# A change to a kernel

A Trainium2 kernel in raw Bass. Each change is traced through the code before it is run; then its result is given, and at the end why.

## The inputs

From the reference program:

~~~python
D_MODEL = 1024
BATCH = 1
SEQ = 512
DEPTH = 1
DEC_BATCH = 1
DEC_SEQ = 256
PAST_LEN = 128
A_HEADS = 4
A_HD = 64
A_VD = 2 * A_HD
A_ROT = A_HD // 4
A_THETA = 500000.0
Q_BLOCK = 128
R_HEADS = 4
R_DK = 64
R_DV = 2 * R_DK
R_CHUNK = 128
R_THETA = 10000.0
N_GROUPS = 4
EXPERTS_PER_GROUP = 8
N_EXPERTS = N_GROUPS * EXPERTS_PER_GROUP
TOP_K = 2
D_EXPERT = 512
EXPERT_BLOCK = 256
EPS = 1e-6
A_QK_W = A_HEADS * 2 * A_HD
A_V_W = A_HEADS * A_VD
R_QK_W = R_HEADS * R_DK
R_V_W = R_HEADS * R_DV
IN_WIDTHS = (A_QK_W, A_QK_W, A_V_W, R_QK_W, R_QK_W, R_V_W, R_V_W, D_MODEL, D_MODEL)
D_IN = sum(IN_WIDTHS)
kernel_name = 'hybrid_diffattn_retention_hmoe'
_drawn_inputs = setup_inputs
def setup_inputs(seed: int = 0) -> dict:
    key = jax.random.key(seed)
    ks = jax.random.split(key, 24)
    f32 = jnp.float32
    def nrm(k, shape, scale):
        return jax.random.normal(k, shape, f32) * scale
    base_decay = jnp.log(-jnp.log1p(-(2.0 ** (-5.0 - jnp.arange(R_HEADS, dtype=f32)))))
    return {
        'x_prompt': nrm(ks[0], (BATCH, SEQ, D_MODEL), 1.0),
        'x_sample': nrm(ks[1], (DEC_BATCH, DEC_SEQ, D_MODEL), 1.0),
        'attn_norm_g': 1.0 + nrm(ks[2], (DEPTH, D_MODEL), 0.02),
        'w_in': nrm(ks[3], (DEPTH, D_MODEL, D_IN), D_MODEL ** -0.5),
        'lam_q1': nrm(ks[4], (DEPTH, A_HD), 0.1),
        'lam_k1': nrm(ks[5], (DEPTH, A_HD), 0.1),
        'lam_q2': nrm(ks[6], (DEPTH, A_HD), 0.1),
        'lam_k2': nrm(ks[7], (DEPTH, A_HD), 0.1),
        'subln_g': 1.0 + nrm(ks[8], (DEPTH, A_VD), 0.02),
        'ret_decay_f': base_decay[None, :] + nrm(ks[9], (DEPTH, R_HEADS), 0.05),
        'ret_decay_b': base_decay[None, :] + nrm(ks[10], (DEPTH, R_HEADS), 0.05),
        'w_pa': nrm(ks[11], (DEPTH, A_V_W, D_MODEL), A_V_W ** -0.5),
        'w_pb': nrm(ks[12], (DEPTH, R_V_W, D_MODEL), R_V_W ** -0.5),
        'w_out': nrm(ks[13], (DEPTH, D_MODEL, D_MODEL), D_MODEL ** -0.5),
        'ffn_norm_g': 1.0 + nrm(ks[14], (DEPTH, D_MODEL), 0.02),
        'w_rg': nrm(ks[15], (DEPTH, D_MODEL, N_GROUPS), D_MODEL ** -0.5),
        'b_rg': nrm(ks[16], (DEPTH, N_GROUPS), 0.01),
        'w_re': nrm(ks[17], (DEPTH, N_GROUPS, D_MODEL, EXPERTS_PER_GROUP), D_MODEL ** -0.5),
        'b_re': nrm(ks[18], (DEPTH, N_GROUPS, EXPERTS_PER_GROUP), 0.01),
        'w1': nrm(ks[19], (DEPTH, N_EXPERTS, D_MODEL, D_EXPERT), D_MODEL ** -0.5),
        'w3': nrm(ks[20], (DEPTH, N_EXPERTS, D_MODEL, D_EXPERT), D_MODEL ** -0.5),
        'w2': nrm(ks[21], (DEPTH, N_EXPERTS, D_EXPERT, D_MODEL), D_EXPERT ** -0.5),
        'final_norm_g': 1.0 + nrm(ks[22], (D_MODEL,), 0.02),
    }
def setup_inputs(seed=0):
    import zlib
    import numpy as np
    out = dict(_drawn_inputs(seed))
    spreads = {}
    factors = {'subln_g': 2.948,
     'b_rg': 15.713,
     'b_re': 7.74,
     'final_norm_g': 22.544,
     'ffn_norm_g': 2.703}
    for name, (base, spread) in spreads.items():
        noise = np.random.default_rng([zlib.crc32(name.encode()), seed]).standard_normal(out[name].shape)
        drawn = base * np.exp(spread * noise) if base else spread * noise
        out[name] = jnp.asarray(drawn.astype(out[name].dtype))
    for name, factor in factors.items():
        out[name] = (out[name] * factor).astype(out[name].dtype)
    return out
~~~

## The kernel

This version passes the check below. Parts that the changes do not touch are left out, as marked.

~~~python
from contextlib import ExitStack
import concourse.bass as bass
from concourse import mybir
F32 = mybir.dt.float32
F32R = mybir.dt.float32r
I32 = mybir.dt.int32
U32 = mybir.dt.uint32
ALU = mybir.AluOpType
ACT = mybir.ActivationFunctionType
AX = mybir.AxisListType
P = 128
D = 1024
KC = D // P
SEQS = (512, 256)
T = sum(SEQS)
NT = T // P
H = 4
HD = 64
VD = 128
D_IN = 5120
NCH = D_IN // 512
C_Q, C_V, C_R, C_VR, C_GR, C_GA, C_GB = 0, 1024, 1536, 2048, 2560, 3072, 4096
NG, EPG = 4, 8
NE = NG * EPG
FF = 512
CAP = 64
MAXB = T // CAP
NOV = (2 * T) // (CAP + 1)
NB = NE + NOV
CODES = 1024
RING = 3
EW = 12288
EPS = 1e-6
LAM_INIT = 0.8 - 0.6
KB = 1024
RELW = 7 * P
PIECE = 2048
RAWS = 6
HLS = 4
ZP = 2 * NCH
PP = 8
PRE = ZP + PP
P_HI = (3, 0, 1, 2)
P_LO = (0, 1, 2, 3)
# ... lines 45 to 51 left out
NCST = _n
# ... lines 53 to 55 left out
    def put(name, v):
        a, b = _c[name]
        t[:, a:b] = v
# ... lines 59 to 79 left out
def hybrid_layer(nc, A):
    ctx = ExitStack()
    base = (nc.sbuf_base + 63) // 64 * 64
    RAW_O, HL_O, D_O, E_O = 0, 48 * KB, 112 * KB, 160 * KB
    def at(name, off, shape, dt=F32):
        return nc.alloc_sbuf_tensor_at(name, shape, dt, offset=base + off)
# ... lines 86 to 95 left out
    CST_O = E_O
    cst = at("cst", CST_O, [P, NCST])
    W_O = CST_O + (NCST * 4 + 63) // 64 * 64
    off = [W_O]
    def small(name, shape, dt=F32):
        n = 4
        for s in shape[1:]:
            n *= s
        t = at(name, off[0], shape, dt)
        off[0] += (n + 31) // 32 * 32
        return t
# ... lines 107 to 129 left out
    F_O = off[0]
    FREE = 212800 - F_O
# ... lines 132 to 182 left out
    REL_O = CST_O + _c["rel"][0] * 4
# ... lines 184 to 197 left out
    ps = [ctx.enter_context(nc.psum_tensor(f"ps{i}", [P, 512], F32)) for i in range(8)]
    def C(name):
        a, b = _c[name]
        return cst[:, a:b]
    ident = C("ident")
    z_d = nc.dram_tensor("z_scratch", [T, D_IN], F32, kind="Internal").ap()
    xn_d = nc.dram_tensor("xn_scratch", [T, 2, D], F32, kind="Internal").ap()
    xn_halves = xn_d.rearrange("t k (h n) -> (t k h) n", h=2)
    x2_d = nc.dram_tensor("x2_scratch", [T, D], F32, kind="Internal").ap()
    y_d = nc.dram_tensor("y_scratch", [T, 2, D], F32, kind="Internal").ap()
    y_halves = y_d.rearrange("t k (h n) -> (t k h) n", h=2)
    def sem(name):
        return ctx.enter_context(nc.semaphore(name))
    with ctx:
        s_cst = sem("s_cst")
        s_par = sem("s_par")
        s_x = [sem(f"s_xt{t}") for t in range(NT)]
        s_raw = [sem(f"s_raw{s}") for s in range(RAWS)]
        s_hi = sem("s_hi")
        s_lo = sem("s_lo")
        s_pe = sem("s_pe")
        s_sq = sem("s_sq")
        s_dv = sem("s_dv")
        s_rstd1 = sem("s_rstd1")
        s_xs = sem("s_xs")
        s_nT = sem("s_nT")
        s_nth = sem("s_nth")
        s_ntc = sem("s_ntc")
        s_ntl = sem("s_ntl")
        s_zmm = sem("s_zmm")
        s_zev = sem("s_zev")
        s_zst = [sem(f"s_zst{s}") for s in range(4)]
        s_zlq = [sem(f"s_zlq{s}") for s in range(2)]
        s_zlv = [sem(f"s_zlv{s}") for s in range(2)]
        s_decay = sem("s_decay")
        s_lame = sem("s_lame")
        s_warg = sem("s_warg")
        s_wexp = sem("s_wexp")
        s_gsub = sem("s_gsub")
        s_rotv = sem("s_rotv")
        s_rotp = sem("s_rotp")
        s_pl = sem("s_pl")
        s_osq = sem("s_osq")
        s_sg = sem("s_sg")
        s_silu = sem("s_silu")
        s_rstd2 = sem("s_rstd2")
        s_ony = sem("s_ony")
        s_qT = sem("s_qT")
        s_qTc = sem("s_qTc")
        s_sc = sem("s_sc")
        s_sc0 = sem("s_sc0")
        s_mx = sem("s_mx")
        s_ex = sem("s_ex")
        s_a = sem("s_a")
        s_aT = sem("s_aT")
        s_aTc = sem("s_aTc")
        s_o = sem("s_o")
        s_oc = sem("s_oc")
        s_rs = sem("s_rs")
        s_rm = sem("s_rm")
        s_ry = sem("s_ry")
        s_ryc = sem("s_ryc")
        s_on = sem("s_on")
        s_oT = sem("s_oT")
        s_oTh = sem("s_oTh")
        s_oTl = sem("s_oTl")
        s_gl = [sem(f"s_gl{s}") for s in range(2)]
        s_gs = sem("s_gs")
        s_pm = sem("s_pm")
        s_mgd = sem("s_mgd")
        s_mT = sem("s_mT")
        s_mTh = sem("s_mTh")
        s_mTl = sem("s_mTl")
        s_xr = sem("s_xr")
        s_w = sem("s_w")
        s_x2 = sem("s_x2")
        s_x2s = [sem(f"s_x2s{s}") for s in range(3)]
        s_x2l = sem("s_x2l")
        s_rp = sem("s_rp")
        s_wrg = sem("s_wrg")
        s_ini = sem("s_ini")
        s_sq2 = sem("s_sq2")
        s_rr = sem("s_rr")
        s_rst = [sem(f"s_rst{s}") for s in range(2)]
        s_rTm = sem("s_rTm")
        s_rTc = sem("s_rTc")
        s_lg = sem("s_lg")
        s_rx = sem("s_rx")
        s_re = sem("s_re")
        s_Ab = sem("s_Ab")
        s_rk = sem("s_rk")
        s_bc = sem("s_bc")
        s_br = sem("s_br")
        s_tb = sem("s_tb")
        s_tbm = sem("s_tbm")
        s_ic = sem("s_ic")
        s_nb = sem("s_nb")
        s_sgm = sem("s_sgm")
        s_w1 = [sem(f"s_w1{s}") for s in range(RING)]
        s_w3 = [sem(f"s_w3{s}") for s in range(RING)]
        s_w2 = [sem(f"s_w2{s}") for s in range(RING)]
        s_c13 = sem("s_c13")
        s_cw2 = sem("s_cw2")
        s_ga = sem("s_ga")
        s_gb = sem("s_gb")
        s_gc = sem("s_gc")
        s_gx = sem("s_gx")
        s_idx = sem("s_idx")
        s_tx = sem("s_tx")
        s_xt = sem("s_xt")
        s_13 = sem("s_13")
        s_sge = sem("s_sge")
        s_hm = sem("s_hm")
        s_hh = sem("s_hh")
        s_hT = sem("s_hT")
        s_hTc = sem("s_hTc")
        s_y = sem("s_y")
        s_yc = sem("s_yc")
        s_ys = sem("s_ys")
        s_md = sem("s_md")
        s_zr = sem("s_zr")
        s_is = sem("s_is")
        s_ids = sem("s_ids")
        s_g1 = [sem(f"s_g1{t}") for t in range(NT)]
        s_c2 = sem("s_c2")
        s_sq3 = sem("s_sq3")
        s_yl = sem("s_yl")
        s_gf = sem("s_gf")
        s_out = sem("s_out")
        block = ctx.enter_context(nc.Block())
        x_tiles = [A["x_prompt"][0, t * P:(t + 1) * P, :] for t in range(4)] + \
                  [A["x_sample"][0, t * P:(t + 1) * P, :] for t in range(2)]
        o_tiles = [A["y_prompt"][0, t * P:(t + 1) * P, :] for t in range(4)] + \
                  [A["y_sample"][0, t * P:(t + 1) * P, :] for t in range(2)]
        w_in = A["w_in"][0].rearrange("(p c) n -> p c n", c=KC)
        w_out = A["w_out"][0].rearrange("(p c) n -> p c n", c=KC)
        w_pab = [A[n][0].rearrange("(h p) n -> p h n", p=P) for n in ("w_pa", "w_pb")]
        e_w = [A[n][0].rearrange("e (h p c) f -> e p h (c f)", h=2, p=P) for n in ("w1", "w3", "w2")]
        O_BANK = ((2, 3, 2, 3), (5, 7, 4, 6))
        def expert_of(eng, b):
            return eng.value_load(served[0:1, bass.ds(b, 1)], min_val=0, max_val=NE)
        SEQ_T0 = (0, 4)
        SEQ_NT = (4, 2)
        ITS = [(s, h, qt) for s in range(2) for h in range(H) for qt in range(SEQ_NT[s])]
        def rotary(eng, link, v, half, cs, sn, tmp):
            groups = v.shape[1]
            x1, x2_ = v[:, :, 0:half], v[:, :, half:2 * half]
            cb, sb = (a.unsqueeze(1).to_broadcast([P, groups, half]) for a in (cs, sn))
            r = [tmp[:, k, :].rearrange("p (g d) -> p g d", d=half) for k in range(4)]
            eng.tensor_tensor(r[0], x1, cb, ALU.mult)
            eng.tensor_tensor(r[1], x2_, sb, ALU.mult)
            eng.tensor_tensor(r[2], x2_, cb, ALU.mult)
            link(eng.tensor_tensor(r[3], x1, sb, ALU.mult))
            eng.tensor_tensor(x1, r[0], r[1], ALU.subtract)
            link(eng.tensor_tensor(x2_, r[2], r[3], ALU.add))
        @block.sync
        def _(sp):
            for t in range(2):
                sp.dma_start(xin[:, t, :], x_tiles[t]).then_inc(s_x[t], 16)
            sp.dma_start(cst[:, :], A["consts"]).then_inc(s_cst, 16)
            sp.dma_start(gn1[:, :], A["attn_norm_g"][0].rearrange("(p c) -> p c", c=KC)).then_inc(s_par, 16)
            sp.dma_start(gsub[:, :], A["subln_g"][0].rearrange("(p c) -> p c", c=1)).then_inc(s_par, 16)
            sp.dma_start(decay[:, 0:4], A["ret_decay_f"].partition_broadcast(P)[:, 0, :]).then_inc(s_par, 16)
            sp.dma_start(decay[:, 4:8], A["ret_decay_b"].partition_broadcast(P)[:, 0, :]).then_inc(s_par, 16)
            for k, n in enumerate(("lam_q1", "lam_k1", "lam_q2", "lam_k2")):
                sp.dma_start(lamr[:, k, :], A[n].partition_broadcast(P)[:, 0, :]).then_inc(s_par, 16)
            def z_piece(i, j):
                c = bass.ds(i * 1024 + (j // 2) * 512, 512)
                sp.dma_start(raw[j][:, :].rearrange("p (c n) -> p c n", n=512),
                             w_in[:, 4 * (j % 2):4 * (j % 2) + 4, c]).then_inc(s_raw[j], 16)
            z_piece(0, 0)
            for t in range(2, NT):
                sp.dma_start(xin[:, t, :], x_tiles[t]).then_inc(s_x[t], 16)
                if t == 3:
                    z_piece(0, 1)
            z_piece(0, 2)
            z_piece(0, 3)
            def z_pieces(i):
                for j in range(4):
                    sp.wait_ge(s_lo, 4 * i + (j - 3))
                    z_piece(i, j)
            with sp.Fori(1, NCH // 2 - 1) as i:
                z_pieces(i)
            def z_rows(s, dst, c0, n, done):
                t0, nt = SEQ_T0[s], SEQ_NT[s]
                rows = z_d[t0 * P:(t0 + nt) * P, :].rearrange("(t p) n -> p t n", p=P)
                sp.dma_start(dst[s][:, :, :], rows[:, :, c0:c0 + n]).then_inc(done[s], 16)
            for k in range(4):
                sp.wait_ge(s_zst[k], 16 * 6 * NT // 4)
            z_rows(0, zqk, C_Q, 1024, s_zlq)
            z_rows(0, zr, C_R, 512, s_zlq)
            z_pieces(NCH // 2 - 1)
            sp.wait_ge(s_zmm, NCH * NT)
            z_rows(0, zv, C_V, 512, s_zlv)
            z_rows(0, zvr, C_VR, 512, s_zlv)
            z_rows(0, zgr, C_GR, 512, s_zlv)
            sp.wait_ge(s_lo, ZP)
            z_rows(1, zqk, C_Q, 1024, s_zlq)
            z_rows(1, zr, C_R, 512, s_zlq)
            z_rows(1, zv, C_V, 512, s_zlv)
            z_rows(1, zvr, C_VR, 512, s_zlv)
            z_rows(1, zgr, C_GR, 512, s_zlv)
            def p_piece(p):
                slot = (3 + p) % RAWS
                dst = raw[slot][:, :].rearrange("p (c n) -> p c n", n=512)
                if p < 4:
                    src = w_pab[p % 2][:, :, (p // 2) * 512:(p // 2) * 512 + 512]
                else:
                    q = p - 4
                    src = w_out[:, 4 * (q % 2):4 * (q % 2) + 4, (q // 2) * 512:(q // 2) * 512 + 512]
                sp.dma_start(dst, src).then_inc(s_raw[slot], 16)
            def gate_half(k):
                m, t = k // NT, k % NT
                if k >= 2:
                    sp.wait_ge(s_mgd, k - 1)
                rows = z_d[t * P:(t + 1) * P, C_GA:C_GA + 2 * D].rearrange("p (b n) -> p b n", b=2)
                sp.dma_start(gat[k % 2][:, :, :], rows[:, :, m * 512:(m + 1) * 512]).then_inc(s_gl[k % 2], 16)
# ... lines 415 to 442 left out
            def weight(x, slot, k, done):
                c = slot * EW + k * 2 * PIECE
                sp.dma_start(rawe[:, c:c + 2 * PIECE].rearrange("p (h n) -> p h n", h=2),
                             e_w[k][bass.ds(x, 1)][0]).then_inc(done[slot], 16)
            def expert(p, x, slot=None):
                held = not isinstance(p, int) or p >= RING
                slot = p % RING if slot is None else slot
                if held:
                    sp.wait_ge(s_c13, 2 * p - (2 * RING - 2))
                weight(x, slot, 0, s_w1)
                weight(x, slot, 1, s_w3)
                if held:
                    sp.wait_ge(s_cw2, p - (RING - 1))
                weight(x, slot, 2, s_w2)
            def x2_out(t):
                sp.dma_start(x2_d[t * P:(t + 1) * P, :], x2[t % 3][:, :]).then_inc(s_x2s[t % 3], 16)
# ... lines 459 to 477 left out
            with sp.Fori(0, 2) as i:
                for q in range(12):
                    expert(12 * i + (8 + q), 3 * i + (EPG * (q % NG) + 2 + q // NG), (8 + q) % RING)
            sp.wait_ge(s_c13, 2 * NE - 4)
            sp.wait_ge(s_cw2, NE - 2)
            for s in range(3):
# ... lines 484 to 494 left out
        def _(pe):
            def split_mm(out, ah, al, bh, bl, first, last):
                pe.matmul(out, ah, bh, start=first, stop=False)
                pe.matmul(out, ah, bl, start=False, stop=False)
                return pe.matmul(out, al, bh, start=False, stop=last)
# ... lines 500 to 540 left out
            def to_columns(s):
                for g in range(12):
                    G = 12 * s + g
# ... lines 544 to 551 left out
            def outputs_to_columns(s, b, h):
                O = 8 * s + 4 * b + h
# ... lines 554 to 569 left out
            def attend(s, i0):
                nt = SEQ_NT[s]
                S = nt * P
# ... lines 573 to 586 left out
                def ret_scores(n):
                    _, h, kt = ITS[n]
                    rows = slice((h % 2) * HD, (h % 2 + 1) * HD)
                    if n >= 1:
                        pe.wait_ge(s_rm, n)
                    pe.matmul(ps[6][:, 0:S], rqkT[rows, 1, h // 2, kt * P:(kt + 1) * P],
                              rqkT[rows, 0, h // 2, 0:S], start=True, stop=True).then_inc(s_rs, 1)
# ... lines 594 to 652 left out
                    pe.wait_ge(s_oTl, 16)
                if n >= 4:
                    pe.wait_ge(s_pm, n - 3)
                if t == 0:
                    pe.wait_ge(s_lo, ZP + m + 1)
                for h in range(H):
                    mm = split_mm(ps[n % 4][:, :], oTh[m % 2][:, h, t * P:(t + 1) * P],
                                  oTl[m % 2][:, h, t * P:(t + 1) * P], whi[P_HI[m]][:, h * 512:(h + 1) * 512],
                                  wlo[P_LO[m]][:, h * 512:(h + 1) * 512], h == 0, h == H - 1)
                mm.then_inc(s_gs, 1)
            def merged_to_columns(t):
                pe.wait_ge(s_mgd, NT + t + 1)
                for j in range(2):
                    n = 2 * t + j
                    if n >= 2:
                        pe.wait_ge(s_mTl, n - 1)
                    for c in range(4):
                        mm = pe.transpose(ps[4 + n % 2][:, c * P:(c + 1) * P], mg[:, t, 4 * j + c::KC], ident)
                    mm.then_inc(s_mT, 1)
            def route_columns(t):
                pe.wait_ge(s_x2, 2 * t + 2)
                if t >= 1:
                    pe.wait_ge(s_rTc, 2 * t)
                for j in range(2):
                    for c in range(4):
                        mm = pe.transpose(ps[j][:, c * P:(c + 1) * P], x2[t % 3][:, 4 * j + c::KC], ident)
                    mm.then_inc(s_rTm, 1)
            def logits(t):
                pe.wait_ge(s_rTc, 2 * t + 2)
                if t == 0:
                    pe.wait_ge(s_wrg, 1)
                if t >= 1:
                    pe.wait_ge(s_rx, t)
                for c in range(KC):
                    mm = pe.matmul(ps[2][:, 0:NG + NE], rT[:, c, :], wrt[:, c, :],
                                   start=(c == 0), stop=(c == KC - 1))
                mm.then_inc(s_lg, 1)
            merged_to_columns(0)
            for t in range(NT):
                if t + 1 < NT:
                    merged_to_columns(t + 1)
                pe.wait_ge(s_mTl, 2 * t + 2)
                for n in range(2):
                    if t >= 1:
                        pe.wait_ge(s_x2, 2 * t + n - 1)
                    for j in range(2):
                        p = 2 * n + j
                        if t == 0:
                            pe.wait_ge(s_lo, ZP + 4 + p + 1)
                        for k in range(4):
                            c = 4 * j + k
                            mm = split_mm(ps[6 + n][:, :], mTh[t % 2][:, c, :], mTl[t % 2][:, c, :],
                                          whi[P_HI[p]][:, k * 512:(k + 1) * 512],
                                          wlo[P_LO[p]][:, k * 512:(k + 1) * 512],
                                          c == 0, c == KC - 1)
                        if t == NT - 1 and j == 0:
                            mm.then_inc(s_pe, 1)
                        if t >= 1 and n == 1 and j == 0:
                            logits(t - 1)
                    mm.then_inc(s_w, 1)
                    if t >= 1 and n == 0:
                        route_columns(t - 1)
            route_columns(NT - 1)
            picked = Ab[:, :, :].rearrange("p t e -> p (t e)")
            def count(a, b, first, last):
                pe.matmul(ps[3][:, a * NE:b * NE], C("tri"), picked[:, a * NE:b * NE],
                          start=first, stop=False, skip_group_check=True)
                for u in range(1, NT + 1 - a):
                    w = min(b, NT + 1 - u)
                    mm = pe.matmul(ps[3][:, (a + u) * NE:(w + u) * NE], C("ones"), picked[:, a * NE:w * NE],
                                   start=False, stop=(last and u == NT - a), skip_group_check=True)
                return mm
            pe.wait_ge(s_Ab, 1)
            count(0, NT - 2, True, False)
            logits(NT - 1)
            pe.wait_ge(s_Ab, 2)
            count(NT - 2, NT, False, True).then_inc(s_rk, 1)
            for q in range(2 * NT):
                pe.wait_ge(s_tb, q + 1)
                pe.matmul(ps[4][:, 0:NB + 1], Rt[:, q % NT, :], Bt[:, q, :],
                          start=(q == 0), stop=(q == 2 * NT - 1)).then_inc(s_tbm, 1)
                if q == NT + 2:
                    pe.wait_ge(s_bc, 1)
                    pe.matmul(ps[5][0:1, 0:P], bcol[:, 0:1], ident, start=True, stop=True).then_inc(s_br, 1)
            pe.wait_ge(s_nb, 1)
            nb = pe.value_load(nbi[0:1, 0:1], min_val=NE, max_val=NB)
            def rows_to_columns(b):
                pe.wait_ge(s_gx, 16 * b + 16)
                for c in range(4):
                    mm = pe.transpose(ps[2][:, c * P:(c + 1) * P], xg[:, c::4], ident)
                mm.then_inc(s_tx, 1)
            def up(b):
                pe.wait_ge(s_xt, b + 1)
                for h in range(2):
                    pe.wait_ge((s_ga, s_gb)[h], b + 1)
                    for c in range(4):
                        for u in range(2):
                            mm = pe.matmul(ps[0][u * CAP:(u + 1) * CAP, :], xT[:, c, h * CAP:(h + 1) * CAP],
                                           cur13[h][:, :, c * 512 + u * 256:c * 512 + u * 256 + 256],
                                           start=(h == 0 and c == 0), stop=(h == 1 and c == 3))
                mm.then_inc(s_13, 1)
            def hidden_to_columns(b):
                pe.wait_ge(s_hh, b + 2)
                for k in range(2):
                    mm = pe.transpose(ps[1][:, k * P:(k + 1) * P], hh[:, k::2], ident)
                mm.then_inc(s_hT, 1)
            LAST_W2 = (NE - 1) % RING * EW + 4 * PIECE
            def down(b, last=False):
                pe.wait_ge(s_hTc, b + 1)
                if last:
                    pe.wait_ge(s_w2[(NE - 1) % RING], 16 * (NE // RING + 1))
                else:
                    pe.wait_ge(s_gc, b + 1)
                pe.wait_ge(s_yc, b + 1)
                for h in range(2):
                    for k in range(2):
                        for u in range(2):
                            c = h * PIECE + k * D + u * 512
                            w2 = rawe[:, LAST_W2 + c:LAST_W2 + c + 512] if last else cur2[:, c:c + 512]
                            mm = pe.matmul(ps[6][u * CAP:(u + 1) * CAP, :], hT[:, k, h * CAP:(h + 1) * CAP],
                                           w2, start=(h == 0 and k == 0), stop=(h == 1 and k == 1))
                mm.then_inc(s_y, 1)
            rows_to_columns(0)
            up(0)
            rows_to_columns(1)
            hidden_to_columns(0)
            with pe.Fori(1, nb) as b:
                up(b)
                rows_to_columns(b + 1)
                down(b - 1)
                hidden_to_columns(b)
            down(nb - 1, last=True)
        @block.scalar
        def _(act):
            def hi_piece(slot_raw, use, slot, freed=None):
                act.wait_ge(s_raw[slot_raw], 16 * use)
                if freed is not None:
                    act.wait_ge(*freed)
                act.activation(ehi[slot][:, :], raw[slot_raw][:, :], ACT.Copy).then_inc(s_hi, 1)
            act.wait_ge(s_lame, 1)
            act.activation(lamv[:, 2:4], lamv[:, 0:2], ACT.Exp).then_inc(s_lame, 1)
            act.activation(decay[:, :], decay[:, :], ACT.Exp).then_inc(s_decay, 1)
            def square_row(t):
                act.wait_ge(s_x[t], 16)
                if t:
                    act.wait_ge(s_sq, t - 1)
                act.activation(sqx[0][:, :], xin[:, t, :], ACT.Square, accum_out=ssq[:, t:t + 1]).then_inc(s_sq, 1)
            def scale_row(t):
                act.mul(xin[:, t, :], xin[:, t, :], rstd[:, t:t + 1]).then_inc(s_xs, 1)
            def input_hi(t):
                for n in (2 * t, 2 * t + 1):
                    act.wait_ge(s_ntc, n + 1)
                    act.activation(xTh[:, 4 * (n % 2):4 * (n % 2) + 4, t * P:(t + 1) * P],
                                   junk[:, (n % 2) * 512:(n % 2 + 1) * 512].rearrange("p (c k) -> p c k", k=P),
                                   ACT.Copy).then_inc(s_nth, 1)
            square_row(0)
            act.wait_ge(s_rstd1, 1)
            scale_row(0)
            scale_row(1)
            hi_piece(0, 1, 0)
            square_row(2)
            square_row(3)
            input_hi(0)
            hi_piece(1, 1, 1)
            square_row(4)
            square_row(5)
            input_hi(1)
            act.wait_ge(s_rstd1, 2)
            scale_row(2)
            scale_row(3)
            input_hi(2)
            scale_row(4)
            input_hi(3)
            scale_row(5)
            input_hi(4)
            input_hi(5)
            def z_out(i, m, t):
                n = 12 * i + 6 * m + t
                k = (6 * m + t) % 4
                act.wait_ge(s_zmm, n + 1)
                if not (isinstance(i, int) and i == 0 and 6 * m + t < 4):
                    act.wait_ge(s_zst[k], 48 * i + 16 * ((6 * m + t) // 4))
                act.activation(zst[k][:, :], ps[k][:, :], ACT.Copy).then_inc(s_zev, 1)
            def z_step(i, last=False):
                first = isinstance(i, int) and i == 0
                for m in range(2):
                    for t in range(NT):
                        z_out(i, m, t)
                        if t in (0, 2):
                            j = t // 2
                            if m == 0:
                                hi_piece(2 + j, i + 1, 2 + j,
                                         None if first else (s_zmm, 12 * i) if j else (s_pe, 2 * i))
                            elif not last:
                                hi_piece(j, i + 2, j, (s_zmm, 12 * i + 6) if j else (s_pe, 2 * i + 1))
            z_step(0)
            with act.Fori(1, NCH // 2 - 1) as i:
                z_step(i)
            act.wait_ge(s_warg, 1)
            act.activation(wdec[:, :, :], wdec[:, :, :], ACT.Exp).then_inc(s_wexp, 1)
            z_step(NCH // 2 - 1, last=True)
            act.wait_ge(s_gsub, 1)
            def columns_out(s):
                S = SEQ_NT[s] * P
                for g in range(12):
                    act.wait_ge(s_qT, 12 * s + g + 1)
                    if s == 0 and g == 0:
                        act.wait_ge(s_zmm, NCH * NT)
                    dst = qkT[:, g // 4, g % 4, 0:S] if g < 8 else rqkT[:, (g - 8) // 2, g % 2, 0:S]
                    act.activation(dst, ps[4 + 2 * (g % 2)][:, 0:S], ACT.Copy).then_inc(s_qTc, 1)
            n_sq = [0]
            def square(src, col):
                q = n_sq[0]
                n_sq[0] += 1
                if q >= 4:
                    act.wait_ge(s_osq, q - 3)
                act.activation(sqj[:, q % 4, :], src, ACT.Square, accum_out=ssq[:, col:col + 1]).then_inc(s_osq, 1)
            def attend(s, i0):
                nt = SEQ_NT[s]
                S = nt * P
# ... lines 873 to 883 left out
                def squares(n):
                    _, h, qt = ITS[n]
                    act.wait_ge(s_oc, n + 1)
                    square(oun[s][:, qt, h * VD:(h + 1) * VD], 4 * qt + h)
                    if qt == nt - 1:
                        act.wait_ge(s_ryc, 4 * s + h + 1)
                        for t in range(nt):
                            square(yun[s][:, t, h * VD:(h + 1) * VD], 4 * nt + 4 * t + h)
# ... lines 892 to 915 left out
            def normalise(s, h):
                if h == 0:
                    act.wait_ge(s_rstd2, s + 1)
                nt = SEQ_NT[s]
                for t in range(nt):
                    v = oun[s][:, t, h * VD:(h + 1) * VD]
                    o = act.mul(v, v, rstd[:, 4 * t + h:4 * t + h + 1])
                o.then_inc(s_on, 1)
            def columns_hi(s, q):
                b, h = q // H, q % H
                act.wait_ge(s_oT, 8 * s + q + 1)
                cols = slice(SEQ_T0[s] * P, (SEQ_T0[s] + SEQ_NT[s]) * P)
                act.activation(oTh[b][:, h, cols], ps[O_BANK[s][h]][:, 0:SEQ_NT[s] * P], ACT.Copy,
                               scale=gsub[:, 0:1] if b == 0 else 1.0).then_inc(s_oTh, 1)
# ... lines 930 to 934 left out
            def gate(k):
                act.wait_ge(s_gl[k % 2], 16 * (k // 2 + 1))
                act.activation(gat[k % 2][:, :, :], gat[k % 2][:, :, :], ACT.Sigmoid).then_inc(s_sgm, 1)
            def merge_hi(p):
                hi_piece((3 + p) % RAWS, (6, 1, 1, 6, 6, 6, 7, 2)[p], P_HI[p % 4],
                         (s_gs, (p // 2 - 1) * 2 * NT - (p + 1) % 2) if p >= 4 else None)
# ... lines 941 to 958 left out
            def merged_hi(t):
                for j in range(2):
                    n = 2 * t + j
                    act.wait_ge(s_mT, n + 1)
                    if t >= 2:
                        act.wait_ge(s_w, 2 * (t - 1))
                    act.activation(mTh[t % 2][:, 4 * j:4 * j + 4, :].rearrange("p c k -> p (c k)"),
                                   ps[4 + n % 2][:, :], ACT.Copy).then_inc(s_mTh, 1)
            def route_copy(t):
                for j in range(2):
                    act.wait_ge(s_rTm, 2 * t + j + 1)
                    if t >= 1:
                        act.wait_ge(s_lg, t)
                    act.activation(rT[:, 4 * j:4 * j + 4, :].rearrange("p c k -> p (c k)"),
                                   ps[j][:, :], ACT.Copy).then_inc(s_rTc, 1)
# ... lines 974 to 986 left out
            def first_up(h):
                act.activation(cur13[h][:, :, :], rawe[:, 0:4 * PIECE].rearrange("p (k n) -> p k n", k=2)
                               [:, :, h * PIECE:(h + 1) * PIECE], ACT.Copy).then_inc(s_c13, 1)
            act.wait_ge(s_w1[0], 16)
            act.wait_ge(s_w3[0], 16)
# ... lines 992 to 1002 left out
            act.activation(v6[:, 3, :], v6[:, 2, :], ACT.Exp).then_inc(s_re, 1)
            act.wait_ge(s_c13, 1)
            act.sem_inc(s_ga, 1)
            act.wait_ge(s_cw2, 1)
# ... lines 1007 to 1009 left out
            nb = act.value_load(nbi[0:1, 0:1], min_val=NE, max_val=NB)
            act.wait_ge(s_c13, 2)
            act.sem_inc(s_gb, 1)
            def gate_half_of_hidden(b):
                act.wait_ge(s_13, b + 1)
                act.wait_ge(s_hh, b + 1)
                act.activation(sg[:, :], ps[0][:, 0:256], ACT.Sigmoid).then_inc(s_sge, 1)
            def hidden_out(b):
                act.wait_ge(s_hT, b + 2)
                act.activation(hT[:, :, :].rearrange("p k n -> p (k n)"), ps[1][:, 0:256], ACT.Copy).then_inc(s_hTc, 1)
            def rows_out(b):
                act.wait_ge(s_y, b + 1)
                if not (isinstance(b, int) and b == 0):
                    act.wait_ge(s_ys, 16 * b)
                act.activation(ystage[:, :], ps[6][:, :], ACT.Copy).then_inc(s_yc, 1)
# ... lines 1025 to 1053 left out
        def _(dve):
            n_link = [0]
            def link(ins):
                n_link[0] += 1
                ins.then_inc(s_dv, 1)
                dve.wait_ge(s_dv, n_link[0])
            def lo_piece(slot_raw, slot, q, slot_hi=None):
                dve.wait_ge(s_hi, q)
                hi = ehi[slot if slot_hi is None else slot_hi]
                dve.tensor_tensor(elo[slot][:, :], raw[slot_raw][:, :], hi[:, :].bitcast(F32),
                                  ALU.subtract).then_inc(s_lo, 1)
            def rsqrt(c0, c1, n_mean, link):
                v, y, a = ssq[:, c0:c1], rstd[:, c0:c1], rs_a[:, c0:c1]
                link(dve.tensor_scalar(v, v, 1.0 / n_mean, EPS, ALU.mult, ALU.add))
                link(dve.tensor_scalar(y.bitcast(I32), v.bitcast(I32), -0.5, float(0x5f3759df), ALU.mult, ALU.add))
                for _ in range(3):
                    link(dve.scalar_tensor_tensor(out=a, in0=y, scalar=-0.5, in1=y, op0=ALU.mult, op1=ALU.mult))
                    link(dve.tensor_tensor(a, a, v, ALU.mult))
                    link(dve.scalar_tensor_tensor(out=y, in0=a, scalar=1.5, in1=y, op0=ALU.add, op1=ALU.mult))
            def rsqrt_column(c, n_mean):
                v, y, a, h = ssq[:, c:c + 1], rstd[:, c:c + 1], rs_a[:, c:c + 1], rs_a[:, 16 + c:17 + c]
                dve.tensor_scalar(h, v, -0.5 / n_mean, -0.5 * EPS, ALU.mult, ALU.add)
                link(dve.tensor_scalar(v, v, 1.0 / n_mean, EPS, ALU.mult, ALU.add))
                link(dve.tensor_scalar(y.bitcast(I32), v.bitcast(I32), -0.5, float(0x5f3759df), ALU.mult, ALU.add))
                for _ in range(3):
                    link(dve.scalar_tensor_tensor(out=a, in0=y, scalar=y, in1=h, op0=ALU.mult, op1=ALU.mult))
                    link(dve.scalar_tensor_tensor(out=y, in0=a, scalar=1.5, in1=y, op0=ALU.add, op1=ALU.mult))
# ... lines 1081 to 1099 left out
            def half_columns(n):
                return junk[:, n % 2 * 512:(n % 2 + 1) * 512].rearrange("p (c k) -> p c k", k=P)
            def input_gain(n):
                dve.wait_ge(s_nT, n + 1)
                if n >= 2:
                    dve.wait_ge(s_ntl, n - 1)
                    dve.wait_ge(s_nth, n - 1)
                dve.tensor_tensor(half_columns(n), ps[4 + n % 4][:, :].rearrange("p (c k) -> p c k", k=P),
                                  gn1[:, 4 * (n % 2):4 * (n % 2) + 4].unsqueeze(2).to_broadcast([P, 4, P]),
                                  ALU.mult).then_inc(s_ntc, 1)
            def input_columns(t):
                input_gain(2 * t)
                input_gain(2 * t + 1)
                for n in (2 * t, 2 * t + 1):
                    dve.wait_ge(s_nth, n + 1)
                    sl = (slice(None), slice(4 * (n % 2), 4 * (n % 2) + 4), slice(t * P, (t + 1) * P))
                    dve.tensor_tensor(xTl[sl], half_columns(n), xTh[sl].bitcast(F32), ALU.subtract).then_inc(s_ntl, 1)
# ... lines 1117 to 1127 left out
            def z_lo(i):
                for j in range(4):
                    lo_piece(j, j, 4 * i + (j + 1))
# ... lines 1131 to 1147 left out
            def attend(s, i0):
                nt = SEQ_NT[s]
                S = nt * P
# ... lines 1151 to 1173 left out
                def decayed(n):
                    _, h, kt = ITS[n]
                    dve.wait_ge(s_rs, n + 1)
                    if n >= 2:
                        dve.wait_ge(s_ry, n - 1)
                    dve.scalar_tensor_tensor(out=smk[n % 2][:, 0:S], in0=ps[6][:, 0:S], scalar=HD ** -0.5,
                                             in1=wdec[:, h, (3 - kt) * P:(3 - kt) * P + S],
                                             op0=ALU.mult, op1=ALU.mult).then_inc(s_rm, 1)
# ... lines 1182 to 1208 left out
            def norms(s):
                w = 8 * SEQ_NT[s]
                dve.wait_ge(s_osq, w if s == 0 else 32 + w)
                rsqrt(0, w, VD, link)
                dve.sem_inc(s_rstd2, 1)
# ... lines 1214 to 1224 left out
            def columns_lo(s, q):
                b, h = q // H, q % H
                dve.wait_ge(s_oTh, 8 * s + q + 1)
                cols = slice(SEQ_T0[s] * P, (SEQ_T0[s] + SEQ_NT[s]) * P)
                dve.scalar_tensor_tensor(out=oTl[b][:, h, cols], in0=ps[O_BANK[s][h]][:, 0:SEQ_NT[s] * P],
                                         scalar=gsub[:, 0:1] if b == 0 else 1.0,
                                         in1=oTh[b][:, h, cols].bitcast(F32),
                                         op0=ALU.mult, op1=ALU.subtract).then_inc(s_oTl, 1)
            def merge_lo(p):
                lo_piece((3 + p) % RAWS, P_LO[p % 4], ZP + p + 1, P_HI[p % 4])
# ... lines 1235 to 1272 left out
            def merged_lo(t):
                for j in range(2):
                    n = 2 * t + j
                    dve.wait_ge(s_mTh, n + 1)
                    dve.tensor_tensor(mTl[t % 2][:, 4 * j:4 * j + 4, :].rearrange("p c k -> p (c k)"),
                                      ps[4 + n % 2][:, :],
                                      mTh[t % 2][:, 4 * j:4 * j + 4, :].rearrange("p c k -> p (c k)").bitcast(F32),
                                      ALU.subtract).then_inc(s_mTl, 1)
            def route_logits(t):
                dve.wait_ge(s_lg, t + 1)
                dve.scalar_tensor_tensor(out=lg[:, t, :], in0=ps[2][:, 0:NG + NE], scalar=rstd[:, t:t + 1],
                                         in1=brt[:, :], op0=ALU.mult, op1=ALU.add).then_inc(s_rx, 1)
# ... lines 1285 to 1289 left out
                def b4(v):
                    return v.unsqueeze(2).to_broadcast([P, nt, NG])
                def b32(v):
                    return v.unsqueeze(2).to_broadcast([P, nt, NE])
# ... lines 1294 to 1307 left out
                def pick(out, top):
                    vals, t = sel[:, a:b, :], t1[:, a:b, :]
                    link(dve.tensor_reduce(top, vals, AX.X, ALU.max))
                    link(dve.tensor_tensor(t, vals, b32(top), ALU.is_equal))
                    link(dve.tensor_tensor(t, t, C("erank").unsqueeze(1).to_broadcast([P, nt, NE]), ALU.mult))
                    link(dve.tensor_reduce(v[:, 4, :], t, AX.X, ALU.max))
                    link(dve.tensor_tensor(out, t, b32(v[:, 4, :]), ALU.is_equal))
                pick(A12[:, 0, a:b, :], v[:, 5, :])
                link(dve.scalar_tensor_tensor(out=sel[:, a:b, :], in0=A12[:, 0, a:b, :], scalar=-BIG, in1=sel[:, a:b, :],
                                              op0=ALU.mult, op1=ALU.add))
                pick(A12[:, 1, a:b, :], v[:, 6, :])
                dve.tensor_tensor(Ab[:, a:b, :], A12[:, 0, a:b, :], A12[:, 1, a:b, :], ALU.add).then_inc(s_Ab, 1)
            BIG = 1.0e30
            for t in range(NT):
                if t + 1 < NT:
                    merged_lo(t + 1)
                else:
                    choose(0, NT - 2)
                dve.wait_ge(s_xr, 16 * (t + 1))
                for n in range(2):
                    dve.wait_ge(s_w, 2 * t + n + 1)
                    if t >= 3 and n == 0:
                        dve.wait_ge(s_rTm, 2 * (t - 2))
                        dve.wait_ge(s_x2s[t % 3], 16)
                    dve.tensor_tensor(x2[t % 3][:, n * 512:(n + 1) * 512], ps[6 + n][:, :],
                                      xres[:, n * 512:(n + 1) * 512], ALU.add).then_inc(s_x2, 1)
                dve.wait_ge(s_sq2, t + 1)
                rsqrt_column(t, D)
                if t == 0:
                    dve.wait_ge(s_rp, 16 * 4)
                dve.scalar_tensor_tensor(out=rrow[t % 2][:, :], in0=x2[t % 3][:, :], scalar=rstd[:, t:t + 1],
                                         in1=g2[:, :], op0=ALU.mult, op1=ALU.mult).then_inc(s_rr, 1)
                if t >= 1:
                    route_logits(t - 1)
            route_logits(NT - 1)
            choose(NT - 2, NT)
            dve.memset(zero[:, :], 0.0).then_inc(s_ini, 1)
            dve.wait_ge(s_ini, 1)
            link(dve.tensor_tensor(v6[:, 2, :], v6[:, 6, :], v6[:, 5, :], ALU.subtract))
            dve.sem_inc(s_re, 1)
            dve.wait_ge(s_rk, 1)
            cnt = ps[3][:, NT * NE:(NT + 1) * NE]
            link(dve.tensor_scalar(wint[:, :], cnt, float(CAP - 1), None, ALU.add))
            link(dve.tensor_scalar(wint[:, :], wint[:, :], 6, None, ALU.logical_shift_right))
            link(dve.tensor_scalar(wide[:, :], wint[:, :], 1.0, float(CAP), ALU.max, ALU.mult))
            link(dve.tensor_tensor_scan(ends[:, :], wide[:, :], zero[:, :], 0.0, ALU.add, ALU.add))
            link(dve.tensor_tensor(first[:, :], ends[:, :], wide[:, :], ALU.subtract))
            rank = ps[3][:, 0:NT * NE].rearrange("p (t e) -> p t e", e=NE)
            link(dve.tensor_tensor(t1[:, :, :], rank, first[:, :].unsqueeze(1).to_broadcast([P, NT, NE]), ALU.add))
            link(dve.tensor_tensor(t2[:, :, :, :], A12[:, :, :, :],
                                   t1[:, :, :].unsqueeze(1).to_broadcast([P, 2, NT, NE]), ALU.mult))
            link(dve.tensor_reduce(slotf[:, :, :], t2[:, :, :, :], AX.X, ALU.add))
            link(dve.tensor_copy(sloti[:, :, :], slotf[:, :, :]))
            dve.tensor_scalar(bp[:, 0, :, :], sloti[:, :, :], 6, None, ALU.logical_shift_right)
            link(dve.tensor_scalar(bp[:, 1, :, :], sloti[:, :, :], CAP - 1, None, ALU.bitwise_and))
            link(dve.tensor_copy(sbf[:, :, :, :], bp[:, :, :, :]))
            def one_hot(q):
                k, t = q // NT, q % NT
                if q >= NT:
                    dve.wait_ge(s_tbm, q - NT + 1)
                dve.tensor_scalar(Rt[:, t, :].rearrange("p (h n) -> p h n", h=2),
                                  C("iota")[:, 0:CAP].unsqueeze(1).to_broadcast([P, 2, CAP]), sbf[:, 1, k, t:t + 1], None, ALU.is_equal)
                dve.tensor_scalar(Bt[:, q, :], C("iota")[:, 0:NB + 1], sbf[:, 0, k, t:t + 1],
                                  C("code")[:, q:q + 1], ALU.is_equal, ALU.mult).then_inc(s_tb, 1)
            for q in range(NT):
                one_hot(q)
            here = C("tok")[:, 0:1]
            link(dve.scalar_tensor_tensor(out=last_row[:, :], in0=here.to_broadcast([P, NE]), scalar=float(CAP),
                                          in1=first[:, :], op0=ALU.mult, op1=ALU.subtract))
            link(dve.tensor_scalar(t2[:, 0, 0, :], last_row[:, :], 0.0, None, ALU.is_ge))
            link(dve.tensor_reduce(bcol[:, 2:3], t2[:, 0, 0, :], AX.X, ALU.add))
            dve.tensor_scalar(bcol[:, 0:1], bcol[:, 2:3], -1.0, None, ALU.add).then_inc(s_bc, 1)
            for q in range(NT, 2 * NT):
                one_hot(q)
            dve.tensor_scalar(nbi[:, 1:2], ends[0:1, NE - 1:NE], 1.0 / CAP, -1.0, ALU.mult, ALU.add)
            dve.tensor_scalar(nbi[:, 0:1], ends[0:1, NE - 1:NE], 1.0 / CAP, None, ALU.mult)
            dve.wait_ge(s_br, 1)
            dve.tensor_copy(served[:, :], ps[5][0:1, 0:NB + 1])
            dve.wait_ge(s_tbm, 2 * NT)
            dve.tensor_scalar(idxt[:, :], ps[4][:, 0:NB + 1], -2.0, C("half"), ALU.mult, ALU.add).then_inc(s_nb, 1)
            dve.wait_ge(s_re, 3)
            link(dve.tensor_reduce(v6[:, 7, :], gq[:, 1, :, :], AX.X, ALU.add))
            link(dve.tensor_scalar(v6[:, 8, :], v6[:, 3, :], 1.0, None, ALU.add))
            link(dve.tensor_tensor(v6[:, 7, :], v6[:, 7, :], v6[:, 8, :], ALU.mult))
            link(dve.reciprocal(gates[:, 0, :], v6[:, 7, :]))
            link(dve.tensor_tensor(gates[:, 1, :], gates[:, 0, :], v6[:, 3, :], ALU.mult))
            nb = dve.value_load(nbi[0:1, 0:1], min_val=NE, max_val=NB)
            def columns_of_rows(b):
                dve.wait_ge(s_tx, b + 1)
                if not isinstance(b, int):
                    dve.wait_ge(s_13, b)
                dve.tensor_copy(xT[:, :, :].rearrange("p c k -> p (c k)"), ps[2][:, :]).then_inc(s_xt, 1)
            def hidden(b):
                dve.wait_ge(s_sge, b + 1)
                dve.wait_ge(s_hT, b + 1)
                dve.tensor_tensor(hh[:, :], ps[0][:, 0:256], sg[:, :], ALU.mult).then_inc(s_hm, 1)
                dve.wait_ge(s_hm, b + 1)
                dve.tensor_tensor(hh[:, :], ps[0][:, 256:512], hh[:, :], ALU.mult).then_inc(s_hh, 1)
            def next_up(b):
                e, e1 = expert_of(dve, b), expert_of(dve, b + 1)
                columns_of_rows(b + 1)
                hidden(b)
                with dve.If(e1 > e):
                    for k in (s_w1, s_w3):
                        dve.wait_ge(k[0], 16 * (e1 // 3) + 16)
                        dve.wait_ge(k[1], 16 * ((e1 + 2) // 3))
                        dve.wait_ge(k[2], 16 * ((e1 + 1) // 3) + 16)
                    pair = rawe[:, bass.ds((e1 % RING) * EW, 4 * PIECE)].rearrange("p (k n) -> p k n", k=2)
                    for h in range(2):
                        dve.tensor_copy(cur13[h][:, :, :], pair[:, :, h * PIECE:(h + 1) * PIECE]).then_inc(s_c13, 1)
                dve.wait_ge(s_c13, 2 * e1 + 1)
                dve.sem_inc(s_ga, 1)
                dve.wait_ge(s_c13, 2 * e1 + 2)
                dve.sem_inc(s_gb, 1)
            dve.sem_inc(s_hh, 1)
            dve.sem_inc(s_hT, 1)
            columns_of_rows(0)
            with dve.Fori(0, nb - 1) as b:
                next_up(b)
            hidden(nb - 1)
            def last_norm(a, b):
                dve.wait_ge(s_sq3, b)
                rsqrt(a, b, D, link)
            def combine(t):
                dve.wait_ge(s_g1[t], 16)
                link(dve.scalar_tensor_tensor(out=x2t[:, t, :], in0=ya[t][:, 0, :], scalar=gates[:, 0, t:t + 1],
                                              in1=x2t[:, t, :], op0=ALU.mult, op1=ALU.add))
                dve.scalar_tensor_tensor(out=x2t[:, t, :], in0=ya[t][:, 1, :], scalar=gates[:, 1, t:t + 1],
                                         in1=x2t[:, t, :], op0=ALU.mult, op1=ALU.add).then_inc(s_c2, 1)
            dve.wait_ge(s_x2l, 16)
            def final(t):
                dve.scalar_tensor_tensor(out=yo[t][:, :], in0=x2t[:, t, :], scalar=rstd[:, t:t + 1],
                                         in1=gf[:, :], op0=ALU.mult, op1=ALU.mult).then_inc(s_yl, 1)
            dve.wait_ge(s_gf, 16)
            for t in range(4):
                combine(t)
            last_norm(0, 3)
            combine(4)
            final(0)
            combine(5)
            final(1)
            final(2)
            last_norm(3, NT)
            for t in range(3, NT):
                final(t)
        @block.gpsimd
        def _(pool):
            def z_store(i, u):
                pool.wait_ge(s_zev, 12 * i + (u + 1))
                pool.dma_start(z_d[(u % 6) * P:(u % 6 + 1) * P, bass.ds(i * 1024 + (u // 6) * 512, 512)],
                               zst[u % 4][:, :]).then_inc(s_zst[u % 4], 16)
            with pool.Fori(0, NCH // 2) as i:
                for u in range(12):
                    z_store(i, u)
            n_link = [0]
            def link(ins):
                n_link[0] += 1
                ins.then_inc(s_pl, 1)
                pool.wait_ge(s_pl, n_link[0])
            def rotary_r(s, t):
                for k in range(2):
                    rotary(pool, link, zr[s][:, t, k * 256:(k + 1) * 256].rearrange("p (g d) -> p g d", d=HD), 32,
                           C("cosR")[:, t * 32:(t + 1) * 32], C("sinR")[:, t * 32:(t + 1) * 32], rt_p)
            def silu_steps(s):
                pool.wait_ge(s_sg, s + 1)
                pool.tensor_tensor(silu[s][:, :, :], silu[s][:, :, :], zgr[s][:, :, :], ALU.mult).then_inc(s_silu, 1)
            silu_steps(0)
            pool.wait_ge(s_zlq[1], 32)
            pool.wait_ge(s_warg, 1)
            for t in range(2):
                rotary(pool, link, zqk[1][:, t, :].rearrange("p (g d) -> p g d", d=HD), 8,
                       C("cosA")[:, t * 8:(t + 1) * 8], C("sinA")[:, t * 8:(t + 1) * 8], rt_p)
                rotary_r(1, t)
            pool.sem_inc(s_rotp, 1)
            silu_steps(1)
            pool.wait_ge(s_hi, ZP + 1)
            pool.tensor_tensor(elo[P_LO[0]][:, :], raw[3][:, :], ehi[P_HI[0]][:, :].bitcast(F32),
                               ALU.subtract).then_inc(s_lo, 1)
            pool.wait_ge(s_rp, 16 * 4)
            pool.tensor_tensor(wrt[:, :, :], wrt[:, :, :], gcol[:, :].unsqueeze(2).to_broadcast([P, KC, NG + NE]),
                               ALU.mult).then_inc(s_wrg, 1)
            for t in range(NT):
                pool.wait_ge(s_rr, t + 1)
                pool.dma_start(xn_d[t * P:(t + 1) * P, :, :], rrow[t % 2][:, :].unsqueeze(1).to_broadcast([P, 2, D])).then_inc(s_rst[t % 2], 16)
            for k in range(2):
                pool.wait_ge(s_rst[k], 16 * NT // 2)
            pool.wait_ge(s_rr, NT)
            pool.sem_inc(s_is, 1)
            pool.memset(xg[:, :], 0.0).then_inc(s_zr, 1)
            pool.wait_ge(s_zr, 1)
            pool.wait_ge(s_nb, 1)
            pool.sem_inc(s_idx, 1)
            def gather(b):
                if isinstance(b, int) and b < 2:
                    index = idxt[:, b:b + 1]
                else:
                    pool.tensor_copy(idxb[:, :], idxt[:, bass.ds(b, 1)]).then_inc(s_ic, 1)
                    pool.wait_ge(s_ic, b - 1)
                    pool.sem_inc(s_idx, 1)
                    index = idxb[:, 0:1]
                pool.indirect_dma_start(out=xg[:, :], out_offset=None, in_=xn_halves,
                                        in_offset=bass.IndirectOffsetOnAxis(ap=index, axis=0),
                                        bounds_check=4 * T - 1, oob_is_err=False).then_inc(s_gx, 16)
            def store(b):
                pool.wait_ge(s_yc, b + 2)
                pool.tensor_copy(idxs[:, :], idxt[:, bass.ds(b, 1)]).then_inc(s_is, 1)
                pool.wait_ge(s_is, b + 2)
                pool.sem_inc(s_ids, 1)
                pool.indirect_dma_start(out=y_halves,
                                        out_offset=bass.IndirectOffsetOnAxis(ap=idxs[:, 0:1], axis=0),
                                        in_=ystage[:, :], in_offset=None,
                                        bounds_check=4 * T - 1, oob_is_err=False).then_inc(s_ys, 16)
# ... lines 1520 to 1536 left out
_INS = ['x_prompt', 'x_sample', 'attn_norm_g', 'w_in', 'lam_q1', 'lam_k1', 'lam_q2', 'lam_k2', 'subln_g',
        'ret_decay_f', 'ret_decay_b', 'w_pa', 'w_pb', 'w_out', 'ffn_norm_g',
        'w1', 'w3', 'w2', 'final_norm_g']
_OUTS = [('y_prompt', (1, 512, D)), ('y_sample', (1, 256, D))]
def kernel(**inputs):
# ... lines 1542 to 1552 left out
    for name in _INS + list(laid):
        a = laid[name] if name in laid else _np.ascontiguousarray(inputs[name])
        arrays[f"in_{name}"] = a
        aps[name] = nc.dram_tensor(f"in_{name}", a.shape, _mybir.dt.from_np(a.dtype), kind="ExternalInput").ap()
    for name, shape in _OUTS:
        aps[name] = nc.dram_tensor(f"out_{name}", shape, _mybir.dt.float32, kind="ExternalOutput").ap()
# ... lines 1559 to 1562 left out
~~~

## The check

Each version is built for the chip and then run in the instruction-level simulator with its race detector on. The run must end, and the outputs must be finite and agree with the reference within bounds. A version can fail by a data race, a semaphore race, a deadlock, NaN or inf, wrong values, a read of memory that it has not written, or a refusal by the build. The simulator fills memory that was never written with NaN and refuses most reads of bytes that still belong to an earlier tile.

## Change 1, to the kernel above

~~~diff
--- before.py
+++ after.py
@@ -306,6 +306,7 @@
         s_tx = sem("s_tx")
         s_xt = sem("s_xt")
         s_13 = sem("s_13")
+        s_13a = sem("s_13a")
         s_sge = sem("s_sge")
         s_hm = sem("s_hm")
         s_hh = sem("s_hh")
@@ -750,7 +751,7 @@
                             mm = pe.matmul(ps[0][u * CAP:(u + 1) * CAP, :], xT[:, c, h * CAP:(h + 1) * CAP],
                                            cur13[h][:, :, c * 512 + u * 256:c * 512 + u * 256 + 256],
                                            start=(h == 0 and c == 0), stop=(h == 1 and c == 3))
-                mm.then_inc(s_13, 1)
+                    mm.then_inc((s_13a, s_13)[h], 1)
             def hidden_to_columns(b):
                 pe.wait_ge(s_hh, b + 2)
                 for k in range(2):
@@ -1405,16 +1406,18 @@
                 dve.tensor_tensor(hh[:, :], ps[0][:, 256:512], hh[:, :], ALU.mult).then_inc(s_hh, 1)
             def next_up(b):
                 e, e1 = expert_of(dve, b), expert_of(dve, b + 1)
-                columns_of_rows(b + 1)
-                hidden(b)
                 with dve.If(e1 > e):
                     for k in (s_w1, s_w3):
                         dve.wait_ge(k[0], 16 * (e1 // 3) + 16)
                         dve.wait_ge(k[1], 16 * ((e1 + 2) // 3))
                         dve.wait_ge(k[2], 16 * ((e1 + 1) // 3) + 16)
                     pair = rawe[:, bass.ds((e1 % RING) * EW, 4 * PIECE)].rearrange("p (k n) -> p k n", k=2)
+                    dve.wait_ge(s_c13, 2 * e1)
                     for h in range(2):
+                        dve.wait_ge((s_13a, s_13)[h], b + 1)
                         dve.tensor_copy(cur13[h][:, :, :], pair[:, :, h * PIECE:(h + 1) * PIECE]).then_inc(s_c13, 1)
+                columns_of_rows(b + 1)
+                hidden(b)
                 dve.wait_ge(s_c13, 2 * e1 + 1)
                 dve.sem_inc(s_ga, 1)
                 dve.wait_ge(s_c13, 2 * e1 + 2)
~~~

### Trace

1. Hunks in order.
 - Hunk 1 adds one semaphore, `s_13a`.
 - Hunk 2 (PE `up`) moves the increment inside `for h`: the last matmul of h=0 raises `s_13a`, the last of h=1 raises `s_13`. It touches `cur13[0]`, `cur13[1]` and `ps[0]`.
 - Hunk 3 (DVE `next_up`) moves the `If` with its weight waits and the two `cur13` copies ahead of `columns_of_rows(b + 1)` and `hidden(b)`. It adds `wait_ge(s_c13, 2 * e1)`, plus a wait on `s_13a` or `s_13` at `b + 1` before each copy.

2. Semaphore total: the declarations add up to 145, lists expanded. One more is 146, below the 256 that a core has.

3. Does `s_13` keep its count? Previously there was one increment per `up`. Now `(s_13a, s_13)[h]` gives each semaphore one per `up`, so after `up(b)` both read b+1. The readers at `b + 1` (ACT `gate_half_of_hidden`, DVE `columns_of_rows`) see the same numbers.

4. Can the h=0 copy overwrite `cur13[0]` while PE reads it? The ordering used to come through `hidden(b)`: `s_sge` after `s_13`. That chain no longer precedes the copy. Its replacement is `wait_ge(s_13a, b + 1)`, raised by the last h=0 matmul (c=3, u=1). The Trainium skill states that matmuls start and complete in program order, so the seven earlier h=0 matmuls are done too. The h=1 copy waits for `s_13 >= b + 1`. Both halves are covered.

5. What of ACT's `first_up`, the first writer of `cur13`? At b=0, e=0, e1=1, `s_13a >= 1` needs only `s_ga`, which ACT raises after `s_c13 >= 1`. The second ACT copy could still be pending then. `dve.wait_ge(s_c13, 2 * e1)` asks for 2, both ACT copies, before DVE adds anything. Increments 3 and 4 cannot stand in for 1 and 2. ACT's own `wait_ge(s_c13, 2)` may run when the value is already 3, but 3 is only reachable after 2.

6. Is `2 * e1` right later on? `wide` takes `max` with 1, so every expert has a block and e1 is e or e+1. On entry with e1=e+1, experts 0..e are copied: 2(e+1) = 2*e1. For e1=17 that is 34; for e1=31 it is 62, and the two copies give 64. If e1=e, the branch is skipped and the later waits `2*e1+1` and `2*e1+2` already hold.

7. Do the moved waits close a cycle? At b=0, `columns_of_rows(0)` runs before the loop, so `s_xt`=1 and ACT's `s_ga`, `s_gb` release `up(0)`. At b=5, `up(5)` needs `s_xt >= 6`, `s_ga >= 6` and `s_gb >= 6`, all given by `next_up(4)`. Before `up(5)`, PE runs `hidden_to_columns(4)`, which needs `s_hh >= 6`; that comes from `hidden(4)`, also in `next_up(4)`. PE therefore reaches `up(5)` without `hidden(5)`. The last trip, b=nb-2, has the same shape, and `hidden(nb-1)` still follows the loop.

8. Can the weight waits now block on work behind them? SP loads expert e1's w1 and w3 after `s_c13 >= 2*e1-4`, met at 2*e1. In SP order, expert e1-1's w2 precedes them and needs `s_cw2 >= e1-3`. When `up(b)` runs, `down(b-2)` has already been issued by PE. Its expert is at least e1-3, so `s_cw2` is at least e1-2 through `s_gc`, presumably raised after the unseen ACT copy. The slot 2 target `16 * ((e1 + 1) // 3) + 16` is one load above the printed experts: for e1=2 it asks 32. Expert 5 could never supply that beforehand, so an increment must lie in the omitted SP lines; the target is unchanged.

9. Does moving the copies expose `rawe`? SP reloads slot p%3 only at `s_c13 >= 2p-4`, meaning experts through p-3 are copied in full. Earlier copies only free the slot sooner.

10. PSUM: does `up(b+1)` overwrite `ps[0]` before `hidden(b)` has read it? `hidden_to_columns(b)` waits `s_hh >= b + 2` ahead of `up(b+1)` on PE. `ps[2]` is next written after `up(b+1)`, which waits for `s_xt >= b + 2`. `xT` is rewritten only after `s_13 >= b + 1`. The copies touch SBUF alone.

11. New weights for `up(b+1)`: `s_ga` and `s_gb` still rise after `s_c13` reaches `2*e1+1` and `2*e1+2`, so PE reads finished halves. The operands of the copies are unchanged. ACT's loop body and some SP lines are left out; the verdict does not lean on them beyond step 8.

12. Forecast: the riskiest new access is the first DVE write of `cur13[0]`, now ahead of `hidden(b)`. It is closed by `wait_ge((s_13a, s_13)[h], b + 1)` together with `wait_ge(s_c13, 2 * e1)`. No fault was found, so the version should pass with the same values.

Verdict before the run: it passes the check (chance of passing: 90 in 100).

### Result

The version passed the check. It also gave the right result on a Trainium2 chip.

## Why change 1 passed

A near version failed with a semaphore race:

~~~text
SemaphoreRace: DVE (I-5354) increments semaphore 212:s_c13 from 2 to 3 and is not ordered after SP (I-361)'s wait for it >= 2, which can be met by Activation (I-3764) (incremented it to 2) and also by this update: on hardware the wait may pass after either.
~~~

From that version to this one:

~~~diff
--- before.py
+++ after.py
@@ -1413,4 +1413,5 @@
                         dve.wait_ge(k[2], 16 * ((e1 + 1) // 3) + 16)
                     pair = rawe[:, bass.ds((e1 % RING) * EW, 4 * PIECE)].rearrange("p (k n) -> p k n", k=2)
+                    dve.wait_ge(s_c13, 2 * e1)
                     for h in range(2):
                         dve.wait_ge((s_13a, s_13)[h], b + 1)
~~~

The weakest place is the first trip. ACT fills `cur13` with two copies, raising `s_c13` to 1 and 2. The moved DVE copy for h=0 waits on `s_13a`, raised after the h=0 matmuls, and those need only `s_ga`. ACT raises `s_ga` after `act.wait_ge(s_c13, 1)`, so nothing on that path proves ACT's second copy done.

SP's wait for 2 is `sp.wait_ge(s_c13, 2 * p - (2 * RING - 2))` at p=3. It guards reloading slot 0 of `rawe`, which ACT's second copy reads. The message names exactly this: DVE's update (2 to 3) is not ordered after SP's wait for >= 2, which Activation's increment or DVE's could meet.

The one line added, `dve.wait_ge(s_c13, 2 * e1)`, is 2 for e1=1. DVE then increments only after both ACT copies have counted, so only ACT can supply 2.

The kernel before the change needed no such line: `hidden(b)` came before the copies, and its `s_sge` followed `s_13`, hence `s_gb`, which ACT raises after `act.wait_ge(s_c13, 2)`.

The rule comes from the message: an increment that a wait did not count but that could also meet it must be ordered after that wait or after the increments that the wait counted. On a chip the near version could let SP overwrite slot 0 early (not run).

The trace in hindsight. Step 5 decided it: `s_13a >= 1` needs only `s_ga`, ACT's second copy may be pending, and the new wait asks for 2. It named ACT's wait but not SP's wait for 2, which the near version's message blames; step 9 gives that wait's formula, 2p-4, without working p=3.

The 145 semaphores of step 2, the eight h=0 matmuls behind step 4's "seven earlier", and the counts of 6 in step 7 all recount.

Step 8 leans on left-out lines: "presumably raised after the unseen ACT copy" and "an increment must lie in the omitted SP lines" are guesses. The pass settles that no hang follows in the simulator, and the chip run gave the right result.

To carry over. When a copy that increments a shared semaphore is moved ahead of a wait, trace what its new gate proves about the earlier increments by another engine, and check every wait on that semaphore, on all engines, that the moved increment could now satisfy in their place.
